# A change to a kernel

A Trainium2 kernel in Tile for eight cores. Each change is traced through the code before it is run; then its result is given, and at the end why.

## The inputs

From the reference program:

~~~python
D_MODEL = 1024
BATCH = 1
SEQ = 512
DEPTH = 2
CHUNK = 64
N_META = 16
N_MIXERS = 2
ATTN_WINDOW = 128
WINDOW_CHUNKS = ATTN_WINDOW // CHUNK
HEAD_DIM = 64
N_Q_HEADS = D_MODEL // HEAD_DIM
N_KV_HEADS = N_Q_HEADS // 4
GQA_GROUP = N_Q_HEADS // N_KV_HEADS
Q_DIM = N_Q_HEADS * HEAD_DIM
KV_DIM = N_KV_HEADS * HEAD_DIM
QKV_DIM = Q_DIM + 2 * KV_DIM
GLA_HEADS = 4
GLA_KEY_DIM = D_MODEL // 2
GLA_VAL_DIM = D_MODEL
GLA_DK = GLA_KEY_DIM // GLA_HEADS
GLA_DV = GLA_VAL_DIM // GLA_HEADS
GLA_GATE_RANK = 16
GLA_TAU = 16.0
GLA_IN_DIM = 2 * GLA_KEY_DIM + 2 * GLA_VAL_DIM + GLA_GATE_RANK
N_GROUPS = 4
EXPERTS_PER_GROUP = 4
N_EXPERTS = N_GROUPS * EXPERTS_PER_GROUP
TOP_K = 2
D_EXPERT = D_MODEL // 4
DEEPNORM_ALPHA = (2 * DEPTH) ** 0.25
DEEPNORM_BETA = (8 * DEPTH) ** -0.25
LN_EPS = 1e-5
RMS_EPS = 1e-6
N_ATTN_LAYERS = (DEPTH + 1) // 2
N_GLA_LAYERS = DEPTH // 2
kernel_name = "hybrid_swa_sink_gla_hier_moe_deepnorm"
_drawn_inputs = setup_float32
def setup_float32(seed: int = 0) -> dict:
    key = jax.random.key(0)
    ks = jax.random.split(key, 24)
    def w(k, shape, fan_in, gain=1.0):
        return jax.random.normal(k, shape, jnp.float32) * (fan_in ** -0.5) * gain
    na, ng = N_ATTN_LAYERS, N_GLA_LAYERS
    return {
        'x': jax.random.normal(ks[0], (BATCH, SEQ, D_MODEL), jnp.float32),
        'meta_tokens': jax.random.normal(ks[1], (N_META, D_MODEL), jnp.float32),
        'attn_w_in': w(ks[2], (na, D_MODEL, QKV_DIM), D_MODEL),
        'attn_sinks': 0.5 * jax.random.normal(ks[3], (na, N_Q_HEADS), jnp.float32),
        'attn_w_out': w(ks[4], (na, Q_DIM, D_MODEL), Q_DIM, DEEPNORM_BETA),
        'gla_w_in': w(ks[5], (ng, D_MODEL, GLA_IN_DIM), D_MODEL),
        'gla_w_gate_up': w(ks[6], (ng, GLA_GATE_RANK, GLA_KEY_DIM), GLA_GATE_RANK),
        'gla_b_gate': 0.1 * jax.random.normal(ks[7], (ng, GLA_KEY_DIM), jnp.float32),
        'gla_norm_g': 1.0 + 0.02 * jax.random.normal(ks[8], (ng, GLA_VAL_DIM), jnp.float32),
        'gla_w_out': w(ks[9], (ng, GLA_VAL_DIM, D_MODEL), GLA_VAL_DIM, DEEPNORM_BETA),
        'moe_w_group': w(ks[10], (DEPTH, D_MODEL, N_GROUPS), D_MODEL),
        'moe_b_group': 0.01 * jax.random.normal(ks[11], (DEPTH, N_GROUPS), jnp.float32),
        'moe_w_router': w(ks[12], (DEPTH, N_GROUPS, D_MODEL, EXPERTS_PER_GROUP), D_MODEL),
        'moe_b_router': 0.01 * jax.random.normal(ks[13], (DEPTH, N_GROUPS, EXPERTS_PER_GROUP), jnp.float32),
        'moe_w_gate': w(ks[14], (DEPTH, N_EXPERTS, D_MODEL, D_EXPERT), D_MODEL),
        'moe_w_up': w(ks[15], (DEPTH, N_EXPERTS, D_MODEL, D_EXPERT), D_MODEL),
        'moe_w_down': w(ks[16], (DEPTH, N_EXPERTS, D_EXPERT, D_MODEL), D_EXPERT, DEEPNORM_BETA),
        'ln_g': 1.0 + 0.02 * jax.random.normal(ks[17], (DEPTH, 2, D_MODEL), jnp.float32),
        'ln_b': 0.02 * jax.random.normal(ks[18], (DEPTH, 2, D_MODEL), jnp.float32),
    }
def setup_float32(seed=0):
    import zlib
    import numpy as np
    out = dict(_drawn_inputs(seed))
    spreads = {}
    factors = {'attn_sinks': 6.341,
     'gla_b_gate': 4.829,
     'gla_norm_g': 8.0,
     'moe_b_group': 5.502,
     'moe_b_router': 8.0}
    for name, (base, spread) in spreads.items():
        noise = np.random.default_rng([zlib.crc32(name.encode()), seed]).standard_normal(out[name].shape)
        drawn = base * np.exp(spread * noise) if base else spread * noise
        out[name] = __import__('jax').numpy.asarray(drawn.astype(out[name].dtype))
    for name, factor in factors.items():
        out[name] = (out[name] * factor).astype(out[name].dtype)
    return out
def setup_inputs():
    return {k: jnp.asarray(v).astype(jnp.bfloat16) for k, v in setup_float32(0).items()}
~~~

## The kernel

This version passes the check below. Parts that the changes do not touch are left out, as marked.

~~~python
# ... lines 1 to 3 stand in the diff
F32 = mybir.dt.float32
BF16 = mybir.dt.bfloat16
AF = mybir.ActivationFunctionType
ALU = mybir.AluOpType
AX = mybir.AxisListType
GROUPS = [list(range(8))]
D = 1024
KT = 8
T = 80
NM = 16
C = 20
ALPHA = 4.0 ** 0.25
LN_EPS = 1e-5
RMS_EPS = 1e-6
def input_shard_spec():
    return {}
def _tables():
# ... lines 21 to 25 left out
    dist = np.abs(qpos[:, :, None] - kpos[:, None, :])
    dist[:, :NM, NM:] = 1e9
    dist[0, :, T:] = 1e9
    m0 = np.zeros((8, 128, 2), np.float32)
    m0[0] = 1.0
    m0[:, NM:, 1] = 1.0
    m0[0, :, 1] = 1.0
    const = np.zeros((128, 3, 128), np.float32)
# ... lines 34 to 40 stand in the diff
    dist_t = nc.inline_tensor(dist_np, name="tab_dist")
    m0_t = nc.inline_tensor(m0_np, name="tab_m0")
    const_t = nc.inline_tensor(const_np, name="tab_const")
    slopes = [2.0 ** (-8.0 * (h + 1) / 16.0) for h in range(16)]
# ... lines 45 to 52 stand in the diff
        def mbank():
            return pm.tile([T, 512], F32, name="mx", tag="mx")
# ... lines 55 to 108 stand in the diff
            g_ = ap.tile([T, D], BF16, name=f"lng{i}")
            b_ = ap.tile([T, D], BF16, name=f"lnb{i}")
            sync(out=g_[:], in_=ins["ln_g"][i // 2, i % 2:i % 2 + 1, :].to_broadcast([T, D]))
            sync(out=b_[:], in_=ins["ln_b"][i // 2, i % 2:i % 2 + 1, :].to_broadcast([T, D]))
            lng_b[i] = g_
            lnb_b[i] = b_
        wg, wu, wd = {}, {}, {}
        def load_moe(i):
            pre = "s" if i else "t"
            for e in range(2):
                ts = []
                for j, (nm, kk) in enumerate((("moe_w_gate", KT), ("moe_w_up", KT), ("moe_w_down", 2))):
                    t = wp.tile([128, kk, 2048 // kk], BF16, name=f"m{i}{e}{j}", tag=f"{pre}{e * 3 + j}")
# ... lines 122 to 153 stand in the diff
        rb = ap.tile([T, 2, 2, 20], F32, name="rb")
        lnT = ap.tile([128, 76], F32, name="lnT")
        def setup_dve():
# ... lines 157 to 162 stand in the diff
                nc.gpsimd.tensor_tensor(out=gW[:, i], in0=wv[:, i], in1=gb, op=ALU.mult)
                nc.gpsimd.tensor_tensor(out=bW[:, i], in0=wv[:, i], in1=bb, op=ALU.mult)
                nc.vector.tensor_reduce(out=su[:, i, 0, :].rearrange("p (s n) -> p s n", n=4), in_=gW[:, i].rearrange("p s k n -> p s n k"), axis=AX.X, op=ALU.add)
                nc.vector.tensor_reduce(out=su[:, i, 1, :].rearrange("p (s n) -> p s n", n=4), in_=bW[:, i].rearrange("p s k n -> p s n k"), axis=AX.X, op=ALU.add)
            nc.vector.tensor_tensor(out=su[0:1, :, 1, :], in0=su[0:1, :, 1, :], in1=brow[:], op=ALU.add)
            return su
        def setup_pe(su):
            pb = bank([T, 80])
            nc.tensor.matmul(pb[:], lhsT=ones32[:, 0:T], rhs=su[:].rearrange("p i c n -> p (i c n)"), start=True, stop=True)
            nc.vector.tensor_copy(rb[:].rearrange("p i c n -> p (i c n)"), pb[:])
            pt = bank([128, 76], BF16)
            nc.tensor.transpose(pt[:], rows[:], identb[0:76, 0:76])
            nc.vector.tensor_copy(lnT[:], pt[:])
        def lg(idx, k):
            return lnT[:, idx * 8 + k:idx * 8 + k + 1]
        def lb(idx, k):
            return lnT[:, 32 + idx * 8 + k:33 + idx * 8 + k]
        def stats(mix):
            st = ap.tile([T, 2, 6], F32, name="ln_st")
            for n in range(2):
                nc.vector.bn_stats(out=st[:, n, :], in_=mix[n][:])
            mv = ap.tile([T, 2], F32, name="ln_mv")
            nc.vector.bn_aggr(out=mv[:], in_=st[:])
            rs = ap.tile([T, 1], F32, name="ln_rs")
# ... lines 187 to 195 stand in the diff
                nc.scalar.copy(r[:, n * 512:(n + 1) * 512], mix[n][:])
            return r
        def xhat(r, mv, rs, nmr):
            x = ap.tile([T, D], BF16, name="xhb")
# ... lines 200 to 209 stand in the diff
        def moe(i, mix, hout, after_dispatch, after_return):
# ... lines 211 to 235 stand in the diff
                nc.vector.tensor_reduce(out=gm[:], in_=lgt[:, 0:4], axis=AX.X, op=ALU.max)
                pen = mp.tile([T, 4], F32, name="pen")
                nc.vector.tensor_scalar(out=pen[:], in0=lgt[:, 0:4], scalar1=gm[:], scalar2=1.0, op0=ALU.is_ge, op1=ALU.subtract)
                em = mp.tile([T, 4, 4], F32, name="em")
                nc.vector.scalar_tensor_tensor(out=em[:], in0=pen[:, :, None].to_broadcast([T, 4, 4]), scalar=1e30, in1=lgt[:, 4:20].rearrange("p (g e) -> p g e", g=4), op0=ALU.mult, op1=ALU.add)
                emf = em[:].rearrange("p g e -> p (g e)")
                t8 = mp.tile([T, 8], F32, name="t8")
                nc.vector.max(out=t8[:], in_=emf)
# ... lines 244 to 250 stand in the diff
                iv = iota1[:].rearrange("p (s e) c -> p e s c", e=2)
                pv = posm[:].rearrange("p (s e) -> p e s", e=2)
                for e in range(2):
# ... lines 254 to 267 stand in the diff
                    for e in range(2):
                        cc.wait_inc(cc.sems[e], incs[e], acquire=[rcv[:, e]])
                ngm = mp.tile([T, 2], F32, name="ngm")
                nc.vector.tensor_scalar_mul(ngm[:, 0:1], gm[:], -1.0)
                nc.vector.tensor_scalar_mul(ngm[:, 1:2], t8[:, 0:1], -1.0)
                eg = mp.tile([T, 4], F32, name="eg")
                gs = mp.tile([T, 1], F32, name="gs")
# ... lines 275 to 288 left out
                for e in range(2):
                    nc.vector.tensor_tensor(out=dq[:, e].rearrange("p (s c) -> p s c", s=8), in0=dsp[:, e, :, 0:16], in1=wv[:, e, :, None].to_broadcast([T, 8, 16]), op=ALU.mult)
                    nc.vector.tensor_tensor(out=dq2[:, e].rearrange("p (s c) -> p s c", s=8), in0=dsp[:, e, :, 16:C], in1=wv[:, e, :, None].to_broadcast([T, 8, C - 16]), op=ALU.mult)
                pt = bank([128, 3, T], BF16)
                for e in range(2):
                    nc.tensor.transpose(pt[:, e, :], dq[:, e, :], identb[0:T, 0:T])
                nc.tensor.transpose(pt[0:64, 2, :], dq2[:].rearrange("p e c -> p (e c)"), identb[0:T, 0:T])
# ... lines 296 to 302 stand in the diff
                z2 = mp.tile([64, D], BF16, name=f"z2{i}")
                for e in range(2):
                    ha = mp.tile([128, 2, 128], BF16, name="ha", bufs=2)
                    hc = mp.tile([128, 2, 32], BF16, name="hc", bufs=2)
                    for ft in range(2):
                        pgt = bank([128, 8, C])
                        put = bank([128, 8, C])
# ... lines 310 to 319 left out
                    for n in range(2):
                        s = slice(n * 512, (n + 1) * 512)
                        pa = bank([128, 512])
                        pb = bank([64, 512])
                        for ft in range(2):
                            nc.tensor.matmul(pa[:], lhsT=ha[:, ft], rhs=wd[i, e][:, ft, s], start=(ft == 0), stop=(ft == 1))
                        for ft in range(2):
# ... lines 327 to 333 stand in the diff
                        o = slice(e * 32, e * 32 + 32)
                        a = cc.remote_dma_broadcast_einops(z1[:, e, :], y1[:, e, :], remote_sem=cc.sems[e], rearrange="R (S a) f -> S (R a) f", sizes={"a": 16})
                        b = cc.remote_dma_broadcast_einops(z2[o, :], y2[o, :], remote_sem=cc.sems[e], rearrange="R (S a) f -> S (R a) f", sizes={"a": 4})
                        incs.append(a + b)
                    cc.wait_inc(cc.sems[0], incs[0], acquire=[z1[:, 0, :], z2[0:32, :]])
# ... lines 339 to 344 stand in the diff
                    s = slice(n * 512, (n + 1) * 512)
                    nc.tensor.matmul(out[n][:], lhsT=dwT[:, 1, :], rhs=z1[:, 1, s], start=False, stop=False)
                    last = nc.tensor.matmul(out[n][:], lhsT=dwT[0:64, 2, :], rhs=z2[:, s], start=False, stop=True)
                after_return(last)
                return out
        def after(dmas, inst):
            for d in dmas:
                tc.add_manual_dep(d.ins, inst.ins.name, mybir.DependencyInfo(mybir.DependencyClass.Sync, mybir.DependencyReason.DATA), reason="bulk load behind the exchange")
# ... lines 353 to 358 stand in the diff
            for k in range(4):
                kk = q * 4 + k
                nc.tensor.transpose(pb[:, k, 0:T], xm[:, kk * 128:(kk + 1) * 128], identb[0:T, 0:T])
                nc.tensor.transpose(pb[:, k, T:144], xp[:, kk * 128:(kk + 1) * 128], identb[0:64, 0:64])
            if q == 0:
                nc.vector.tensor_copy(xT[:, 0:4, :], pb[:])
            else:
# ... lines 366 to 374 stand in the diff
                nc.tensor.matmul(pk[:], lhsT=wK[:, k, j * 128:(j + 1) * 128], rhs=xT[:, k, :], start=(k == 0), stop=(k == KT - 1))
            for b in range(2):
# ... lines 377 to 389 stand in the diff
        rden = at.tile([T, 16], F32, name="rden")
# ... lines 391 to 434 stand in the diff
            ov = osb[:].rearrange("p h d -> p (h d)")
            for j in range(2):
                k = q * 2 + j
                nc.tensor.transpose(pb[:, j, :], ov[:, k * 128:(k + 1) * 128], identb[0:T, 0:T])
            nc.vector.tensor_copy(oT[:, q * 2:q * 2 + 2], pb[:])
# ... lines 440 to 460 stand in the diff
        gw = {}
        giw = ins["gla_w_in"][0]
        def gated_cols(lo, n, name, inst):
            w = wp.tile([128, KT, n], BF16, name=name, tag=name)
            d = sync(out=w[:], in_=giw[:, lo:lo + n].rearrange("(k p) n -> p k n", p=128))
            after([d], inst)
            gw[name] = w
        w_gu = ap.tile([16, 512], BF16, name="w_gu")
# ... lines 469 to 506 stand in the diff
                for k in range(KT):
                    nc.tensor.matmul(p[:, h, :], lhsT=w[:, k, h * 128:(h + 1) * 128], rhs=hT[:, k, :], start=(k == 0), stop=(k == KT - 1))
            return p
        def proj_tok(w):
            p = bank([T, 512])
            for k in range(KT):
                nc.tensor.matmul(p[:], lhsT=hT[:, k, :], rhs=w[:, k, :], start=(k == 0), stop=(k == KT - 1))
# ... lines 514 to 574 left out
        pq2 = proj_T(gw["gq"], 4)
        qd = gp.tile([128, 4, T], BF16, name="qd")
        nc.vector.scalar_tensor_tensor(out=qd[:], in0=pq2[:], scalar=128.0 ** -0.5, in1=edec[:], op0=ALU.mult, op1=ALU.mult)
        pA = bank([T, 4, T])
        for h in range(4):
            nc.tensor.matmul(pA[:, h, :], lhsT=kib[:, h, :], rhs=qd[:, h, :], start=True, stop=True)
        aT = gp.tile([T, 4, T], BF16, name="aT")
# ... lines 582 to 588 stand in the diff
        nc.gpsimd.memset(stb[:, 0, :], 0.0)
        nc.scalar.copy(stb[:, 1, :], msr[:, 0, 0:128])
        for j in range(1, 7):
            prev = stt[:, j, :] if j > 1 else msr[:, 0, 0:128]
            nc.vector.scalar_tensor_tensor(out=stt[:, j + 1, :], in0=prev, scalar=dr[:, j:j + 1], in1=msr[:, j, 0:128], op0=ALU.mult, op1=ALU.add)
            nc.scalar.copy(stb[:, j + 1, :], stt[:, j + 1, :])
# ... lines 595 to 607 stand in the diff
        for q in range(2):
            po = bank([128, 2, 2, T])
            for hh in range(2):
# ... lines 611 to 641 stand in the diff
        u = fp.tile([T, D], F32, name="u")
        for n in range(2):
            s = slice(n * 512, (n + 1) * 512)
            nc.vector.scalar_tensor_tensor(out=u[:, s], in0=y2[n][:], scalar=mv[:, 0:1], in1=lng_b[3][:, s], op0=ALU.subtract, op1=ALU.mult)
            nc.vector.scalar_tensor_tensor(out=fin[:, s], in0=u[:, s], scalar=rs[:], in1=lnb_b[3][:, s], op0=ALU.mult, op1=ALU.add)
        allo = [fp.tile([64, 8, 512], BF16, name=f"allo{n}") for n in range(2)]
        with tc.collective(replica_groups=GROUPS, shared_outs=[a[:] for a in allo], sems=2) as cc:
            incs = [cc.remote_dma_broadcast_einops(allo[n][:], fin[NM:T, n * 512:(n + 1) * 512], remote_sem=cc.sems[n], repeat="R p f -> S p R f") for n in range(2)]
# ... lines 650 to 654 left out
~~~

## The check

Each version is built for the chip and then run in the instruction-level simulator with its race detector on. The run must end, and the outputs must be finite and agree with the reference within bounds. A version can fail by a data race, a semaphore race, a deadlock, NaN or inf, wrong values, a read of memory that it has not written, or a refusal by the build. The simulator fills memory that was never written with NaN and refuses most reads of bytes that still belong to an earlier tile. Tile gives a tile its slot at its first write; tiles of one tag take their slots in the order in which the code first writes them, while other ready work may be reordered; a deadlock over slots is found when the kernel is built. The race detector takes semaphore waits and drains, with what follows from them, as order. Queue order serves between TensorE's matmuls and transposes, except in the row-tile case below; on another engine it does not order a compute instruction's write after an earlier compute instruction's read, whatever the distance. It also counts as data races, when nothing orders them, two engines on one PSUM bank and 32-partition quadrant, reads included; two matmuls from different row tiles of one tiling mode into one bank and quadrant; and two Pool instructions in which different Q7 cores both read or both write the same 16 partitions, the cores being counted from each operand's start partition. A wait on an engine's compute instruction covers its earlier compute instructions. Most reads of SBUF or PSUM bytes last written under another tensor's name are refused, padding included.

## Change 1, to the kernel above

~~~diff
--- before.py
+++ after.py
@@ -1,3 +1,4 @@
+import ml_dtypes
 import numpy as np
 import concourse.bass as bass
 from concourse import mybir
@@ -34,7 +35,7 @@
     const[:, 0] = np.eye(128)
     const[:, 1] = np.triu(np.ones((128, 128)), 1)
     const[:, 2] = np.triu(np.ones((128, 128)), 0)
-    return dist.astype(np.float32), m0, const
+    return dist.astype(np.float32), m0, const.astype(ml_dtypes.bfloat16)
 def kernel(tc, ins, outs):
     nc = tc.nc
     dist_np, m0_np, const_np = _tables()
@@ -45,8 +46,10 @@
     with (
         tc.tile_pool(name="wts", bufs=1) as wp,
         tc.tile_pool(name="act", bufs=1) as ap,
-        tc.tile_pool(name="ps", bufs=6, space=bass.MemoryType.PSUM) as pp,
+        tc.tile_pool(name="ps", bufs=5, space=bass.MemoryType.PSUM) as pp,
         tc.tile_pool(name="psm", bufs=2, space=bass.MemoryType.PSUM) as pm,
+        tc.tile_pool(name="psw", bufs=1, space=bass.MemoryType.PSUM) as pw,
+        tc.manual_schedule(),
     ):
         def bank(shape, dt=F32):
             return pp.tile(shape, dt, name="bk", tag="bk")
@@ -55,54 +58,62 @@
         pid = nc.sync.partition_id()
         prev0 = ((pid + 7) % 8) * 64
         sync = nc.sync.dma_start
+        def cols(src, lo, n, name, tag=None):
+            w = wp.tile([128, KT, n], BF16, name=name, tag=tag or name)
+            sync(out=w[:], in_=src[:, lo:lo + n].rearrange("(k p) n -> p k n", p=128))
+            return w
+        warm_in = ap.tile([128, 512], BF16, name="warm_in")
+        nc.vector.memset(warm_in[:], 0.0)
+        warm_out = pw.tile([128, 512], F32, name="warm_out")
+        def warm(n):
+            for _ in range(n):
+                nc.tensor.matmul(warm_out[:], lhsT=warm_in[:, 0:128], rhs=warm_in[:], start=True, stop=True)
+        awi = ins["attn_w_in"][0]
         xm = ap.tile([T, D], BF16, name="xm")
         xp = ap.tile([64, D], BF16, name="xp")
         dist = ap.tile([T, 144], F32, name="dist")
         m0 = ap.tile([128, 2], F32, name="m0")
-        cst = ap.tile([128, 3, 128], F32, name="cst")
+        cstb = ap.tile([128, 3, 128], BF16, name="cstb")
         sinkb = ap.tile([T, 16], BF16, name="sinkb")
-        nc.scalar.dma_start(out=cst[:], in_=const_t[:, :, :])
+        nc.scalar.dma_start(out=cstb[:], in_=const_t[:, :, :])
         nc.scalar.dma_start(out=xm[0:NM, :], in_=ins["meta_tokens"][:, :])
         nc.scalar.dma_start(out=sinkb[:], in_=ins["attn_sinks"][0:1, :].to_broadcast([T, 16]))
+        wK = cols(awi, 1024, 256, "wK", "s0")
         sync(out=xm[NM:T, :], in_=ins["x"][0, bass.ds(pid * 64, 64), :])
         sync(out=xp[:], in_=ins["x"][0, bass.ds(prev0, 64), :])
-        def cols(src, lo, n, name, tag=None):
-            w = wp.tile([128, KT, n], BF16, name=name, tag=tag or name)
-            sync(out=w[:], in_=src[:, lo:lo + n].rearrange("(k p) n -> p k n", p=128))
-            return w
-        awi = ins["attn_w_in"][0]
-        wK = cols(awi, 1024, 256, "wK", "s0")
         sync(out=dist[:], in_=dist_t[bass.ds(pid, 1), :, :].rearrange("o p k -> (o p) k"))
         wV = cols(awi, 1280, 256, "wV", "s1")
-        wQ = [cols(awi, 0, 256, "wQ0", "s2")]
+        wQ = [cols(awi, 0, 256, "wQ0", "s2"), cols(awi, 256, 256, "wQ1", "s3")]
         sync(out=m0[:], in_=m0_t[bass.ds(pid, 1), :, :].rearrange("o p k -> (o p) k"))
-        wr = ap.tile([128, 2, 5, 32], BF16, name="wr")
-        sync(out=wr[:, :, 0, :], in_=ins["moe_w_group"].rearrange("i (p k) n -> p i (k n)", p=128))
-        for i in range(2):
-            sync(out=wr[:, i, 1:5, :], in_=ins["moe_w_router"][i].rearrange("g (p k) n -> p g (k n)", p=128))
-        wQ.append(cols(awi, 256, 256, "wQ1", "s3"))
-        g8 = ap.tile([128, 2, 2, 8], BF16, name="g8")
-        sync(out=g8[:, 0], in_=ins["ln_g"][:, 0, :].rearrange("i (p k) -> p i k", p=128))
-        sync(out=g8[:, 1], in_=ins["ln_b"][:, 0, :].rearrange("i (p k) -> p i k", p=128))
-        brow = ap.tile([1, 2, 20], BF16, name="brow")
-        sync(out=brow[:, :, 0:4], in_=ins["moe_b_group"][None, :, :])
-        sync(out=brow[:, :, 4:20], in_=ins["moe_b_router"].rearrange("i g e -> i (g e)")[None, :, :])
-        rows = ap.tile([76, 128], BF16, name="rows")
-        sync(out=rows[0:32, :], in_=ins["ln_g"].rearrange("i j (k p) -> (i j k) p", p=128))
-        sync(out=rows[32:64, :], in_=ins["ln_b"].rearrange("i j (k p) -> (i j k) p", p=128))
-        sync(out=rows[64:72, :], in_=ins["gla_norm_g"].rearrange("i (k p) -> (i k) p", p=128))
-        sync(out=rows[72:76, :], in_=ins["gla_b_gate"].rearrange("i (k p) -> (i k) p", p=128))
         for q in range(2, 4):
             wQ.append(cols(awi, q * 256, 256, f"wQ{q}", f"s{q + 2}"))
-        wAO = []
         def load_rows(src, name):
             out = []
             for q in range(4):
                 w = wp.tile([128, 2, D], BF16, name=f"{name}{q}", tag=f"ao{q}")
-                sync(out=w[:], in_=src[q * 256:(q + 1) * 256, :].rearrange("(k p) n -> p k n", p=128))
+                d = sync(out=w[:], in_=src[q * 256:(q + 1) * 256, :].rearrange("(k p) n -> p k n", p=128))
                 out.append(w)
-            return out
-        wAO = load_rows(ins["attn_w_out"][0], "wAO")
+                if q == 0:
+                    first = d
+            return out, first
+        wAO, _ = load_rows(ins["attn_w_out"][0], "wAO")
+        wr = ap.tile([128, 2, 5, 32], BF16, name="wr")
+        g8 = ap.tile([128, 2, 2, 8], BF16, name="g8")
+        brow = ap.tile([1, 2, 20], BF16, name="brow")
+        rows = ap.tile([76, 128], BF16, name="rows")
+        pool_loads = [
+            lambda: nc.gpsimd.dma_start(out=wr[:, :, 0, :], in_=ins["moe_w_group"].rearrange("i (p k) n -> p i (k n)", p=128)),
+            lambda: nc.gpsimd.dma_start(out=wr[:, 0, 1:5, :], in_=ins["moe_w_router"][0].rearrange("g (p k) n -> p g (k n)", p=128)),
+            lambda: nc.gpsimd.dma_start(out=wr[:, 1, 1:5, :], in_=ins["moe_w_router"][1].rearrange("g (p k) n -> p g (k n)", p=128)),
+            lambda: nc.gpsimd.dma_start(out=g8[:, 0], in_=ins["ln_g"][:, 0, :].rearrange("i (p k) -> p i k", p=128)),
+            lambda: nc.gpsimd.dma_start(out=g8[:, 1], in_=ins["ln_b"][:, 0, :].rearrange("i (p k) -> p i k", p=128)),
+            lambda: nc.gpsimd.dma_start(out=brow[:, :, 0:4], in_=ins["moe_b_group"][None, :, :]),
+            lambda: nc.gpsimd.dma_start(out=brow[:, :, 4:20], in_=ins["moe_b_router"].rearrange("i g e -> i (g e)")[None, :, :]),
+            lambda: nc.gpsimd.dma_start(out=rows[0:32, :], in_=ins["ln_g"].rearrange("i j (k p) -> (i j k) p", p=128)),
+            lambda: nc.gpsimd.dma_start(out=rows[32:64, :], in_=ins["ln_b"].rearrange("i j (k p) -> (i j k) p", p=128)),
+            lambda: nc.gpsimd.dma_start(out=rows[64:72, :], in_=ins["gla_norm_g"].rearrange("i (k p) -> (i k) p", p=128)),
+            lambda: nc.gpsimd.dma_start(out=rows[72:76, :], in_=ins["gla_b_gate"].rearrange("i (k p) -> (i k) p", p=128)),
+        ]
         lng_b = [None] * 4
         lnb_b = [None] * 4
         def load_ln(i):
@@ -122,32 +133,30 @@
                     sync(out=t[:], in_=ins[nm][i, bass.ds(pid * 2 + e, 1), :, :].rearrange("o (k p) f -> p (o k) f", p=128))
                     ts.append(t)
                 wg[i, e], wu[i, e], wd[i, e] = ts
+        load_ln(0)
         load_moe(0)
-        load_ln(0)
-        load_ln(1)
-        ident = cst[:, 0, :]
-        identb = ap.tile([128, 128], BF16, name="identb")
-        nc.vector.tensor_copy(identb[:], cst[:, 0, :])
-        ustrict = ap.tile([T, T], BF16, name="ustrict")
-        nc.gpsimd.tensor_copy(ustrict[:], cst[0:T, 1, 0:T])
-        iota1 = ap.tile([T, 16, C], F32, name="iota1")
-        nc.gpsimd.iota(iota1[:], pattern=[[0, 16], [1, C]], base=1, channel_multiplier=0, allow_small_or_imprecise_dtypes=True)
-        ones32 = ap.tile([128, 128], F32, name="ones32")
-        nc.gpsimd.memset(ones32[:], 1.0)
-        onesb = ap.tile([128, 128], BF16, name="onesb")
-        nc.gpsimd.memset(onesb[:], 1.0)
-        neghalf = ap.tile([128, 4 * T], F32, name="neghalf")
-        nc.gpsimd.memset(neghalf[:], -0.5)
+        identb = cstb[:, 0, :]
+        ustrict = cstb[0:T, 1, 0:T]
+        dum = ap.tile([1, 2], F32, name="dum")
+        nc.gpsimd.memset(dum[:], 0.0)
         alI = ap.tile([T, T], F32, name="alI")
-        nc.gpsimd.tensor_scalar(out=alI[:], in0=cst[0:T, 0, 0:T], scalar1=ALPHA, scalar2=None, op0=ALU.mult)
+        nc.gpsimd.tensor_scalar(out=alI[:], in0=cstb[0:T, 0, 0:T], scalar1=ALPHA, scalar2=None, op0=ALU.mult)
         alH = ap.tile([T, T], BF16, name="alH")
         nc.gpsimd.tensor_copy(alH[:], alI[:])
         alL = ap.tile([T, T], BF16, name="alL")
         nc.gpsimd.tensor_tensor(out=alL[:], in0=alI[:], in1=alH[:], op=ALU.subtract)
+        pool_loads[0]()
+        pool_loads[1]()
+        pool_loads[3]()
+        pool_loads[4]()
+        pool_loads[2]()
+        cst = ap.tile([128, 3, 128], F32, name="cst")
+        ident = cst[:, 0, :]
+        iota1 = ap.tile([T, 16, C], F32, name="iota1")
+        ones32 = ap.tile([128, 128], F32, name="ones32")
+        onesb = ap.tile([128, 128], BF16, name="onesb")
+        neghalf = ap.tile([128, 4], F32, name="neghalf")
         sink = ap.tile([T, 16], F32, name="sink")
-        nc.vector.tensor_copy(sink[:], sinkb[:])
-        dum = ap.tile([1, 2], F32, name="dum")
-        nc.gpsimd.memset(dum[:], 0.0)
         def preload(func):
             nc.scalar.activation(out=dum[:, 1:2], in_=dum[:, 0:1], func=func)
         gW = ap.tile([128, 2, 5, 8, 4], F32, name="gW")
@@ -157,6 +166,10 @@
             wv = wr[:].rearrange("p i s (k n) -> p i s k n", n=4)
             bW = ap.tile([128, 2, 5, 8, 4], F32, name="bW")
             su = ap.tile([128, 2, 2, 20], F32, name="su")
+            nc.gpsimd.memset(ones32[:], 1.0)
+            nc.gpsimd.memset(onesb[:], 1.0)
+            nc.gpsimd.memset(neghalf[:], -0.5)
+            nc.gpsimd.iota(iota1[:], pattern=[[0, 16], [1, C]], base=1, channel_multiplier=0, allow_small_or_imprecise_dtypes=True)
             for i in range(2):
                 gb = g8[:, 0, i, None, :, None].to_broadcast([128, 5, 8, 4])
                 bb = g8[:, 1, i, None, :, None].to_broadcast([128, 5, 8, 4])
@@ -187,9 +200,11 @@
             ve = ap.tile([T, 1], F32, name="ln_ve")
             nc.vector.tensor_scalar(out=ve[:], in0=mv[:, 1:2], scalar1=LN_EPS, scalar2=None, op0=ALU.add)
             nc.gpsimd.tensor_tensor(out=rs[:], in0=ve[:], in1=neghalf[0:T, 0:1], op=ALU.pow)
+            return mv, rs
+        def neg_mean(mv, rs):
             nmr = ap.tile([T, 1], F32, name="ln_nmr")
             nc.vector.scalar_tensor_tensor(out=nmr[:], in0=mv[:, 0:1], scalar=-1.0, in1=rs[:], op0=ALU.mult, op1=ALU.mult)
-            return mv, rs, nmr
+            return nmr
         def copy_r(mix):
             r = ap.tile([T, D], F32, name="ln_r")
             for n in range(2):
@@ -200,10 +215,14 @@
             nc.vector.tensor_scalar(out=x[:, 0:512], in0=r[:, 0:512], scalar1=mv[:, 0:1], scalar2=rs[:], op0=ALU.subtract, op1=ALU.mult)
             nc.scalar.activation(out=x[:, 512:1024], in_=r[:, 512:1024], func=AF.Identity, scale=rs[:], bias=nmr[:])
             return x
-        def full_h(idx, r, mv, rs, out):
-            nc.gpsimd.tensor_scalar(out=out[:], in0=r[:], scalar1=mv[:, 0:1], scalar2=rs[:], op0=ALU.subtract, op1=ALU.mult)
-            nc.gpsimd.tensor_tensor(out=out[:], in0=out[:], in1=lng_b[idx][:], op=ALU.mult)
-            nc.gpsimd.tensor_tensor(out=out[:], in0=out[:], in1=lnb_b[idx][:], op=ALU.add)
+        def center(idx, r, mv):
+            for n in range(2):
+                s = slice(n * 512, (n + 1) * 512)
+                nc.vector.scalar_tensor_tensor(out=r[:, s], in0=r[:, s], scalar=mv[:, 0:1], in1=lng_b[idx][:, s], op0=ALU.subtract, op1=ALU.mult)
+        def finish_h(idx, r, rs, out):
+            for n in range(2):
+                s = slice(n * 512, (n + 1) * 512)
+                nc.vector.scalar_tensor_tensor(out=out[:, s], in0=r[:, s], scalar=rs[:], in1=lnb_b[idx][:, s], op0=ALU.mult, op1=ALU.add)
         def residual(mix, h):
             for n in range(2):
                 nc.tensor.matmul(mix[n][:], lhsT=alI[:], rhs=h[:, n * 512:(n + 1) * 512], start=True, stop=False)
@@ -211,25 +230,29 @@
             idx = 2 * i
             with tc.tile_pool(name=f"moe{i}", bufs=1, reuse_waits="tile") as mp:
                 r = copy_r(mix)
-                mv, rs, nmr = stats(mix)
+                mv, rs = stats(mix)
+                warm(4)
                 xt = mp.tile([128, KT, T], F32, name="xt")
+                u = mp.tile([T, D], F32, name="u")
                 rv = r[:].rearrange("t (p k) -> t p k", k=8)
                 for q in range(2):
                     pb = bank([128, 4, T])
                     for k in range(4):
                         nc.tensor.transpose(pb[:, k, :], rv[:, :, q * 4 + k], ident[0:T, 0:T])
-                    if q == 0:
-                        nc.scalar.copy(xt[:, 0:4, :], pb[:])
-                    else:
-                        nc.vector.tensor_copy(xt[:, 4:8, :], pb[:])
+                    nc.scalar.copy(xt[:, q * 4:q * 4 + 4, :], pb[:])
+                warm(2)
+                for n in range(2):
+                    s = slice(n * 512, (n + 1) * 512)
+                    nc.vector.scalar_tensor_tensor(out=u[:, s], in0=r[:, s], scalar=mv[:, 0:1], in1=lng_b[idx][:, s], op0=ALU.subtract, op1=ALU.mult)
                 pl = bank([T, 20])
                 for k in range(KT):
                     nc.tensor.matmul(pl[:].rearrange("p (s n) -> p s n", n=4), lhsT=xt[:, k, :], rhs=gW[:, i, :, k, :], start=(k == 0), stop=(k == KT - 1))
+                warm(4)
+                nmr = neg_mean(mv, rs)
                 c1 = mp.tile([T, 20], F32, name="c1")
                 nc.vector.scalar_tensor_tensor(out=c1[:], in0=rb[:, i, 0, :], scalar=nmr[:], in1=rb[:, i, 1, :], op0=ALU.mult, op1=ALU.add)
                 xb = ap.tile([T, D], BF16, name="xhb")
-                nc.scalar.activation(out=xb[:, 512:1024], in_=r[:, 512:1024], func=AF.Identity, scale=rs[:], bias=nmr[:])
-                nc.scalar.activation(out=xb[:, 0:512], in_=r[:, 0:512], func=AF.Identity, scale=rs[:], bias=nmr[:])
+                finish_h(idx, u, rs, xb)
                 lgt = mp.tile([T, 20], F32, name="lgt")
                 nc.vector.scalar_tensor_tensor(out=lgt[:], in0=pl[:], scalar=rs[:], in1=c1[:], op0=ALU.mult, op1=ALU.add)
                 gm = mp.tile([T, 1], F32, name="gm")
@@ -244,7 +267,8 @@
                 sel = mp.tile([T, 16], BF16, name="sel")
                 nc.vector.tensor_scalar(out=sel[:], in0=emf, scalar1=t8[:, 1:2], scalar2=m0[0:T, 1:2], op0=ALU.is_ge, op1=ALU.mult)
                 pq = bank([T, 16])
-                nc.tensor.matmul(pq[:], lhsT=ustrict[:], rhs=sel[:], start=True, stop=True)
+                nc.tensor.matmul(pq[:], lhsT=ustrict, rhs=sel[:], start=True, stop=True)
+                warm(3)
                 posm = mp.tile([T, 16], F32, name="posm")
                 nc.vector.scalar_tensor_tensor(out=posm[:], in0=pq[:], scalar=1.0, in1=sel[:], op0=ALU.add, op1=ALU.mult)
                 dsp = mp.tile([T, 2, 8, C], BF16, name="dsp")
@@ -254,14 +278,17 @@
                     nc.vector.tensor_tensor(out=dsp[:, e], in0=iv[:, e], in1=pv[:, e, :, None].to_broadcast([T, 8, C]), op=ALU.is_equal)
                 snd = mp.tile([128, 2, 8, KT, C], BF16, name="snd")
                 rcv = mp.tile([128, 2, 8, KT, C], BF16, name=f"rcv{i}")
+                snv = snd[:].rearrange("p e s k c -> p e k s c")
                 for e in range(2):
-                    for k in range(KT):
-                        pg = bank([128, 8, C])
-                        nc.tensor.matmul(pg[:].rearrange("p s c -> p (s c)"), lhsT=xb[:, k * 128:(k + 1) * 128], rhs=dsp[:, e].rearrange("p s c -> p (s c)"), start=True, stop=True)
-                        if k % 2 == 0:
-                            nc.scalar.activation(out=snd[:, e, :, k, :], in_=pg[:], func=AF.Identity, scale=lg(idx, k), bias=lb(idx, k))
+                    for j, (lo, hi) in enumerate(((0, 3), (3, 6), (6, 8))):
+                        pg = bank([128, 3, 8 * C])
+                        for k in range(lo, hi):
+                            nc.tensor.matmul(pg[:, k - lo, :], lhsT=xb[:, k * 128:(k + 1) * 128], rhs=dsp[:, e].rearrange("p s c -> p (s c)"), start=True, stop=True)
+                        src = pg[:, 0:hi - lo, :].rearrange("p k (s c) -> p k s c", c=C)
+                        if (e + j) % 2 == 0:
+                            nc.scalar.copy(snv[:, e, lo:hi], src)
                         else:
-                            nc.vector.tensor_scalar(out=snd[:, e, :, k, :], in0=pg[:], scalar1=lg(idx, k), scalar2=lb(idx, k), op0=ALU.mult, op1=ALU.add)
+                            nc.vector.tensor_copy(snv[:, e, lo:hi], src)
                 f = "p s k c -> p s (k c)"
                 with tc.collective(replica_groups=GROUPS, shared_outs=[rcv[:]], sems=2) as cc:
                     incs = [cc.remote_dma_broadcast_einops(rcv[:, e].rearrange(f), snd[:, e].rearrange(f), remote_sem=cc.sems[e], rearrange="R p S f -> S p R f") for e in range(2)]
@@ -296,7 +323,8 @@
                 dwT = mp.tile([128, 3, T], BF16, name="dwT")
                 nc.vector.tensor_copy(dwT[:, 0:2, :], pt[:, 0:2, :])
                 nc.vector.tensor_copy(dwT[0:64, 2, :], pt[0:64, 2, :])
-                full_h(idx, r, mv, rs, hout)
+                finish_h(idx, u, rs, hout)
+                warm(6)
                 y1 = mp.tile([128, 2, D], BF16, name="y1")
                 y2 = mp.tile([64, D], BF16, name="y2")
                 z1 = mp.tile([128, 2, D], BF16, name=f"z1{i}")
@@ -327,7 +355,7 @@
                             nc.tensor.matmul(pb[o, :], lhsT=hc[:, ft], rhs=wd[i, e][:, ft, s], start=(ft == 0), stop=(ft == 1))
                         nc.vector.tensor_copy(y1[:, e, s], pa[:])
                         nc.scalar.copy(y2[o, s], pb[o, :])
-                preload(AF.Exp)
+                preload(AF.Ln)
                 with tc.collective(replica_groups=GROUPS, shared_outs=[z1[:], z2[:]], sems=2) as cc:
                     incs = []
                     for e in range(2):
@@ -339,6 +367,7 @@
                     cc.wait_inc(cc.sems[1], incs[1], acquire=[z1[:, 1, :], z2[32:64, :]])
                 out = [mbank(), mbank()]
                 residual(out, hout)
+                warm(2)
                 for n in range(2):
                     nc.tensor.matmul(out[n][:], lhsT=dwT[:, 0, :], rhs=z1[:, 0, n * 512:(n + 1) * 512], start=False, stop=False)
                 for n in range(2):
@@ -353,6 +382,8 @@
         attn_cm = tc.tile_pool(name="attn", bufs=1, reuse_waits="tile")
         at = attn_cm.__enter__()
         preload(AF.Exp)
+        warm(8)
+        nc.vector.tensor_copy(sink[:], sinkb[:])
         xT = at.tile([128, KT, 144], BF16, name="xT")
         for q in range(2):
             pb = bank([128, 4, 144], BF16)
@@ -366,9 +397,14 @@
                 nc.scalar.copy(xT[:, 4:8, :], pb[:])
         bias = at.tile([T, 16, 144], F32, name="bias")
         for h in range(16):
-            nc.gpsimd.tensor_scalar(out=bias[:, h, :], in0=dist[:], scalar1=-slopes[h], scalar2=None, op0=ALU.mult)
+            eng = nc.vector if h < 5 else nc.gpsimd
+            eng.tensor_scalar(out=bias[:, h, :], in0=dist[:], scalar1=-slopes[h], scalar2=None, op0=ALU.mult)
+            if h >= 9 and h < 15:
+                pool_loads[h - 4]()
+        warm(2)
         kT = at.tile([128, 4, 144], BF16, name="kT")
-        v = at.tile([72, 2, 256], BF16, name="v")
+        v = at.tile([72, 2, 4, 65], BF16, name="v")
+        nc.gpsimd.memset(v[:, :, :, 64:65], 1.0)
         for j in range(2):
             pk = bank([128, 144])
             for k in range(KT):
@@ -377,13 +413,12 @@
                 src = pk[b * 64:b * 64 + 64, :]
                 nc.vector.tensor_copy(kT[0:64, 2 * j + b, :], src)
                 nc.scalar.copy(kT[64:128, 2 * j + b, :], src)
-        pv = bank([72, 2, 256])
+        pv = bank([72, 2, 4, 64])
         for b in range(2):
             for k in range(KT):
-                nc.tensor.matmul(pv[:, b, :], lhsT=xT[:, k, b * 72:(b + 1) * 72], rhs=wV[:, k, :], start=(k == 0), stop=(k == KT - 1))
-        nc.vector.tensor_copy(v[:], pv[:])
+                nc.tensor.matmul(pv[:, b], lhsT=xT[:, k, b * 72:(b + 1) * 72], rhs=wV[:, k, :], start=(k == 0), stop=(k == KT - 1))
+        nc.vector.tensor_copy(v[:, :, :, 0:64], pv[:])
         prob = at.tile([T, 16, 144], BF16, name="prob")
-        sums = at.tile([T, 16], F32, name="sums")
         mx = at.tile([T, 16], F32, name="mx")
         negm = at.tile([T, 16], F32, name="negm")
         es = at.tile([T, 16], F32, name="es")
@@ -391,44 +426,47 @@
         pT = at.tile([72, 16, 2, T], BF16, name="pT")
         osb = at.tile([T, 16, 64], BF16, name="osb")
         oT = at.tile([128, KT, T], BF16, name="oT")
-        def scores(q):
+        qTs = {}
+        def queries(q):
             pq = bank([128, 2, T])
             for m in range(2):
                 for k in range(KT):
                     nc.tensor.matmul(pq[:, m, :], lhsT=wQ[q][:, k, m * 128:(m + 1) * 128], rhs=xT[:, k, 0:T], start=(k == 0), stop=(k == KT - 1))
-            qT = at.tile([128, 2, T], BF16, name="qT", bufs=2)
-            nc.scalar.activation(out=qT[:], in_=pq[:], func=AF.Copy, scale=0.125)
+            qTs[q] = at.tile([128, 2, T], BF16, name="qT", bufs=3)
+            nc.scalar.activation(out=qTs[q][:], in_=pq[:], func=AF.Copy, scale=0.125)
+        def scores(q):
             gs = slice(q * 4, q * 4 + 4)
             sb = at.tile([T, 4, 144], F32, name="sb", bufs=2)
             for half in range(2):
                 ps = bank([T, 2, 144])
                 o = slice(half * 64, half * 64 + 64)
                 for jj in range(2):
-                    nc.tensor.matmul(ps[:, jj, :], lhsT=qT[o, jj, :], rhs=kT[o, q, :], start=True, stop=True)
+                    nc.tensor.matmul(ps[:, jj, :], lhsT=qTs[q][o, jj, :], rhs=kT[o, q, :], start=True, stop=True)
                 for jj in range(2):
                     h = q * 4 + half + 2 * jj
                     nc.vector.tensor_tensor_reduce(out=sb[:, half + 2 * jj, :], in0=ps[:, jj, :], in1=bias[:, h, :], scale=1.0, scalar=sink[:, h:h + 1], op0=ALU.add, op1=ALU.max, accum_out=mx[:, h:h + 1])
             nc.vector.tensor_scalar_mul(negm[:, gs], mx[:, gs], -1.0)
             for hh in range(4):
                 h = q * 4 + hh
-                nc.scalar.activation(out=prob[:, h, :], in_=sb[:, hh, :], func=AF.Exp, bias=negm[:, h:h + 1], accum_out=sums[:, h:h + 1])
+                nc.scalar.activation(out=prob[:, h, :], in_=sb[:, hh, :], func=AF.Exp, bias=negm[:, h:h + 1])
             nc.vector.tensor_tensor(out=es[:, gs], in0=sink[:, gs], in1=negm[:, gs], op=ALU.add)
             nc.scalar.activation(out=es[:, gs], in_=es[:, gs], func=AF.Exp)
-            nc.vector.tensor_tensor(out=rden[:, gs], in0=es[:, gs], in1=sums[:, gs], op=ALU.add)
-            nc.vector.reciprocal(rden[:, gs], rden[:, gs])
-        def values(q):
+        def flip(q):
             pb = bank([72, 4, 2, T], BF16)
             for hh in range(4):
                 for b in range(2):
                     nc.tensor.transpose(pb[:, hh, b, :], prob[:, q * 4 + hh, b * 72:(b + 1) * 72], identb[0:T, 0:T])
             nc.vector.tensor_copy(pT[:, q * 4:q * 4 + 2], pb[:, 0:2])
             nc.scalar.copy(pT[:, q * 4 + 2:q * 4 + 4], pb[:, 2:4])
-            po = bank([T, 4, 64])
+        def values(q):
+            po = bank([T, 4, 65])
             for hh in range(4):
                 for b in range(2):
-                    nc.tensor.matmul(po[:, hh, :], lhsT=pT[:, q * 4 + hh, b, :], rhs=v[:, b, q * 64:q * 64 + 64], start=(b == 0), stop=(b == 1))
+                    nc.tensor.matmul(po[:, hh, :], lhsT=pT[:, q * 4 + hh, b, :], rhs=v[:, b, q, :], start=(b == 0), stop=(b == 1))
             gs = slice(q * 4, q * 4 + 4)
-            nc.vector.tensor_tensor(out=osb[:, gs, :], in0=po[:], in1=rden[:, gs, None].to_broadcast([T, 4, 64]), op=ALU.mult)
+            nc.vector.tensor_tensor(out=rden[:, gs], in0=es[:, gs], in1=po[:, :, 64], op=ALU.add)
+            nc.vector.reciprocal(rden[:, gs], rden[:, gs])
+            nc.vector.tensor_tensor(out=osb[:, gs, :], in0=po[:, :, 0:64], in1=rden[:, gs, None].to_broadcast([T, 4, 64]), op=ALU.mult)
         mix = [mbank(), mbank()]
         def project(q):
             pb = bank([128, 2, T], BF16)
@@ -440,21 +478,32 @@
             for n in range(2):
                 for j in range(2):
                     nc.tensor.matmul(mix[n][:], lhsT=oT[:, q * 2 + j, :], rhs=wAO[q][:, j, n * 512:(n + 1) * 512], start=False, stop=(q == 3 and j == 1))
-        scores(0)
-        su = setup_dve()
-        scores(1)
-        values(0)
-        setup_pe(su)
-        scores(2)
-        values(1)
-        scores(3)
-        values(2)
+        queries(0)
         for n in range(2):
             for w, st_ in ((alH, True), (alL, False)):
                 nc.tensor.matmul(mix[n][:], lhsT=w[:], rhs=xm[:, n * 512:(n + 1) * 512], start=st_, stop=False)
+        scores(0)
+        queries(1)
+        warm(2)
+        su = setup_dve()
+        scores(1)
+        flip(0)
+        queries(2)
+        warm(2)
+        scores(2)
+        values(0)
+        flip(1)
+        queries(3)
+        setup_pe(su)
+        nc.gpsimd.tensor_copy(cst[:], cstb[:])
+        scores(3)
+        values(1)
         project(0)
+        flip(2)
+        values(2)
+        project(1)
+        flip(3)
         values(3)
-        project(1)
         project(2)
         project(3)
         attn_cm.__exit__(None, None, None)
@@ -469,38 +518,46 @@
         w_gu32 = ap.tile([16, 512], F32, name="w_gu32")
         def load_gla1(inst):
             gated_cols(3072, 16, "gl", inst)
-            after([sync(out=w_gu[:], in_=ins["gla_w_gate_up"][0])], inst)
+            sync(out=w_gu[:], in_=ins["gla_w_gate_up"][0])
             gated_cols(512, 512, "gk", inst)
             gated_cols(1024, 512, "gv0", inst)
             gated_cols(1536, 512, "gv1", inst)
+            load_ln(1)
         def load_gla2(inst):
             gated_cols(0, 512, "gq", inst)
             gated_cols(2048, 512, "gr0", inst)
             gated_cols(2560, 512, "gr1", inst)
-            gw["go"] = load_rows(ins["gla_w_out"][0], "wGO")
+        def load_gla3(inst):
+            gw["go"], d = load_rows(ins["gla_w_out"][0], "wGO")
+            after([d], inst)
+            load_ln(2)
+            load_moe(1)
+            load_ln(3)
         h1 = ap.tile([T, D], F32, name="h1")
         y = moe(0, mix, h1, load_gla1, load_gla2)
-        nc.gpsimd.tensor_copy(w_gu32[:], w_gu[:])
         h2 = ap.tile([T, D], F32, name="h2")
         r = copy_r(y)
-        mv, rs, nmr = stats(y)
+        mv, rs = stats(y)
+        nmr = neg_mean(mv, rs)
         xb = xhat(r, mv, rs, nmr)
+        warm(5)
+        nc.gpsimd.tensor_copy(w_gu32[:], w_gu[:])
         gla_cm = tc.tile_pool(name="gla", bufs=1, reuse_waits="tile")
         gp = gla_cm.__enter__()
         hT = gp.tile([128, KT, T], BF16, name="hT")
         pb = bank([128, KT, T], BF16)
         for k in range(KT):
             nc.tensor.transpose(pb[:, k, :], xb[:, k * 128:(k + 1) * 128], identb[0:T, 0:T])
+        warm(3)
         for k in range(KT):
-            if k % 2 == 0:
+            if k in (0, 2, 4, 5, 7):
                 nc.vector.tensor_scalar(out=hT[:, k, :], in0=pb[:, k, :], scalar1=lg(1, k), scalar2=lb(1, k), op0=ALU.mult, op1=ALU.add)
             else:
                 nc.scalar.activation(out=hT[:, k, :], in_=pb[:, k, :], func=AF.Identity, scale=lg(1, k), bias=lb(1, k))
-        full_h(1, r, mv, rs, h2)
         smask = gp.tile([128, T], F32, name="smask")
-        nc.vector.tensor_copy(smask[:], ones32[:, 0:T])
-        nc.vector.tensor_copy(smask[:, NM:NM + 1], m0[:, 0:1])
-        caus = cst[0:T, 2, 0:T]
+        nc.gpsimd.memset(smask[:], 1.0)
+        nc.gpsimd.tensor_copy(smask[:, NM:NM + 1], m0[:, 0:1])
+        caus = cstb[0:T, 2, 0:T]
         def proj_T(w, n):
             p = bank([128, n, T])
             for h in range(n):
@@ -582,7 +639,6 @@
         nc.vector.scalar_tensor_tensor(out=aT[:], in0=pA[:], scalar=3e38, in1=caus[:, None, :].to_broadcast([T, 4, T]), op0=ALU.min, op1=ALU.mult)
         dr = gp.tile([128, 8], F32, name="dr")
         nc.scalar.activation(out=dr[:], in_=msr32[:, :, 64], func=AF.Exp, scale=1.0 / 16)
-        preload(AF.Silu)
         stt = gp.tile([128, 8, 128], F32, name="stt")
         stb = gp.tile([128, 8, 128], BF16, name="stb")
         stg = gp.tile([128, 8, 128], BF16, name="stg")
@@ -595,13 +651,20 @@
         with tc.collective(replica_groups=GROUPS, shared_outs=[stg[:]], sems=1) as cc:
             inc = cc.remote_dma_broadcast_einops(stg[:], stb[:], remote_sem=cc.sems[0], rearrange="R p S f -> S p R f")
             cc.wait_inc(cc.sems[0], inc, acquire=[stg[:]])
+        preload(AF.Silu)
+        center(1, r, mv)
+        finish_h(1, r, rs, h2)
         gate = gp.tile([128, 8, T], F32, name="gate")
         for n in range(2):
             pr = proj_T(gw[f"gr{n}"], 4)
             nc.scalar.activation(out=gate[:, n * 4:n * 4 + 4, :], in_=pr[:], func=AF.Silu)
-            nc.gpsimd.tensor_tensor(out=gate[:, n * 4:n * 4 + 4, :], in0=gate[:, n * 4:n * 4 + 4, :], in1=lnT[:, 64 + n * 4:68 + n * 4, None].to_broadcast([128, 4, T]), op=ALU.mult)
+            nc.vector.tensor_tensor(out=gate[:, n * 4:n * 4 + 4, :], in0=gate[:, n * 4:n * 4 + 4, :], in1=lnT[:, 64 + n * 4:68 + n * 4, None].to_broadcast([128, 4, T]), op=ALU.mult)
+        preload(AF.Ln)
         mix2 = [mbank(), mbank()]
         residual(mix2, h2)
+        warm(3)
+        eps = gp.tile([128, 1], F32, name="eps")
+        nc.gpsimd.memset(eps[:], RMS_EPS)
         sq = gp.tile([128, 4, 2, T], BF16, name="sq")
         u0 = gp.tile([128, 4, 2, T], F32, name="u0")
         pos = []
@@ -611,31 +674,30 @@
                 h = q * 2 + hh
                 for j in range(2):
                     nc.tensor.matmul(po[:, hh, j, :], lhsT=vt[:, h * 256 + j * 128:h * 256 + (j + 1) * 128], rhs=aT[:, h, :], start=True, stop=False)
-                    nc.tensor.matmul(po[:, hh, j, :], lhsT=stg[:, 2 * h + j, :], rhs=qd[:, h, :], start=False, stop=True)
+                    lm = nc.tensor.matmul(po[:, hh, j, :], lhsT=stg[:, 2 * h + j, :], rhs=qd[:, h, :], start=False, stop=True)
             nc.scalar.activation(out=sq[:, 2 * q:2 * q + 2], in_=po[:], func=AF.Square)
             nc.vector.tensor_tensor(out=u0[:, 2 * q:2 * q + 2], in0=po[:], in1=gate[:].rearrange("p (h j) t -> p h j t", j=2)[:, 2 * q:2 * q + 2], op=ALU.mult)
+            if q == 0:
+                load_gla3(lm)
         og = gp.tile([128, 4, 2, T], BF16, name="og")
         ms = gp.tile([128, 4, T], F32, name="ms")
+        warm(2)
         for q in range(2):
             pss = bank([128, 2, T])
             hs = slice(2 * q, 2 * q + 2)
             for j in range(2):
                 nc.tensor.matmul(pss[:], lhsT=onesb[:], rhs=sq[:, hs, j, :], start=(j == 0), stop=(j == 1))
-            nc.vector.tensor_scalar(out=ms[:, hs, :], in0=pss[:], scalar1=1.0 / 256, scalar2=RMS_EPS, op0=ALU.mult, op1=ALU.add)
-            nc.gpsimd.tensor_tensor(out=ms[:, hs, :], in0=ms[:, hs, :], in1=neghalf[:, 0:2 * T].rearrange("p (h t) -> p h t", h=2), op=ALU.pow)
+            nc.scalar.activation(out=ms[:, hs, :], in_=pss[:], func=AF.Ln, scale=1.0 / 256, bias=eps[:])
+            nc.scalar.activation(out=ms[:, hs, :], in_=ms[:, hs, :], func=AF.Exp, scale=-0.5)
             nc.vector.tensor_tensor(out=og[:, hs], in0=u0[:, hs], in1=ms[:, hs, None, :].to_broadcast([128, 2, 2, T]), op=ALU.mult)
-        preload(AF.Exp)
-        last = None
+        warm(3)
         for n in range(2):
             for k in range(KT):
-                last = nc.tensor.matmul(mix2[n][:], lhsT=og[:, k // 2, k % 2, :], rhs=gw["go"][k // 2][:, k % 2, n * 512:(n + 1) * 512], start=False, stop=(k == KT - 1))
+                nc.tensor.matmul(mix2[n][:], lhsT=og[:, k // 2, k % 2, :], rhs=gw["go"][k // 2][:, k % 2, n * 512:(n + 1) * 512], start=False, stop=(k == KT - 1))
         gla_cm.__exit__(None, None, None)
-        load_ln(2)
-        load_moe(1)
-        load_ln(3)
         h3 = ap.tile([T, D], F32, name="h1")
         y2 = moe(1, mix2, h3, lambda i_: None, lambda i_: None)
-        mv, rs, nmr = stats(y2)
+        mv, rs = stats(y2)
         fin_cm = tc.tile_pool(name="finp", bufs=1, reuse_waits="tile")
         fp = fin_cm.__enter__()
         fin = fp.tile([T, D], BF16, name="fin")
~~~

### Trace

**1. Hunks in order.**
- `_tables` returns `const` as bf16.
- Pools: `ps` 6 to 5 banks, new `psw` with 1, and `tc.manual_schedule()`.
- Loads: `cstb` bf16, `warm_in`, `warm_out`, `warm(n)`. `wr`, `g8`, `brow` and `rows` move to Pool lambdas. `load_rows` returns a pair.
- `identb` and `ustrict` become views of `cstb`. `cst` is filled later and `neghalf` narrows to 4 columns. Memsets move into `setup_dve`.
- `stats` splits off `neg_mean`; `full_h` becomes `center` plus `finish_h`.
- moe: new `u`; `xb` holds the full normalized h; dispatch uses three banks per expert.
- Attention: `v` gains a ones column, `queries` and `flip` are split out, `sums` goes, phases are reordered.
- GLA: `smask`, `caus`, gate multiply, rms by Ln/Exp, `load_gla3`, new preloads.

**2. PSUM capacity.** Banks: 5 + 2 + 1 = 8, and the Trainium skill gives 8 per partition. `warm_out` is [128,512] F32 = 2048 bytes, one bank. `pg` [128,3,160] F32 = 1920 bytes; `po` [T,4,65] = 1040; `pv` [72,2,4,64] = 2048. All fit.

**3. Can five `bk` slots jam with queues held in written order?** A slot is freed by its readers, so a jam needs a reader written after a tile that waits for that slot. `queries` reads `pq` at once, each `ps` is read inside its half, `flip` copies `pb` directly, and `values` ends with the read of `po`. The experts hold `pgt` and `put`, then `pa` and `pb`. In `project` the visible copy frees `pb` before the next allocation. At most a few tiles are open, and no printed reader waits for a later tile.

**4. `mx` slots.** Attention's `mix` takes both. `copy_r(mix)` and `stats(mix)` read them early in moe, before `out = [mbank(), mbank()]`. `y` is read by `copy_r(y)` and `stats(y)` before `mix2`, and `mix2` by moe(1) before its `out`. The `alH`/`alL` start matmuls now precede `scores(0)`. Nothing else writes those banks before `project(0)`, whose matmuls have `start=False`. With `warm_out` in its own bank, no `start=True` there clears the sums.

**5. Pool loads.** Indices 0, 1, 3, 4 and 2 are issued first. Then h = 9..14 gives `h - 4` = 5..10. All eleven run once, before `setup_dve` reads `wr`, `g8` and `brow` and before `setup_pe` reads `rows`. No load transposes, so SWDGE is legal.

**6. Late constants: is `ident` read before `cst` exists?** `nc.gpsimd.tensor_copy(cst[:], cstb[:])` follows `setup_pe(su)`. The first read of `ident` is moe(0)'s transposes, later. `ones32` is set in `setup_dve` before `setup_pe`; `neghalf` before the first `stats`, whose only printed use is column 0. `identb` and `ustrict` are views of `cstb`, loaded by DMA; 0 and 1 are exact in bf16. `alI` is computed in F32 from it.

**7. Attention arithmetic.** `v[:, :, :, 64:65]` gets 1.0 from Pool and 0:64 from Vector, covering all 65. Column 64 of `po` sums the bf16 `prob` over both key blocks, and `es` adds the sink. That normalizes by the weights actually used. `rden` takes one PSUM input. `qT` has three slots: the fourth write, `queries(3)`, comes after `scores(0)` used slot 0. `pv[:, b]` is [72,4,64] against a flat 256-column `rhs`: counts agree and the region is contiguous, though the passing code usually reshaped to equal ranks. The Trainium skill does not say whether the builder requires that.

**8. Scores halves use K=64 row tiles at 0 and 64.** Each half takes its own `ps`, and a slot is reused only after its readers. The two row tiles do not meet in one bank.

**9. moe normalization.** `u = (r - mean)*g`, then `finish_h` gives `u*rs + b`, the layer norm. `xb` carries it, so dispatch drops `lg`/`lb`. Empty slots used to hold the bias and now hold 0; the combine weight is built from `dsp`, so they carry no weight. Trips (0,3), (3,6), (6,8): the last writes two sections and reads `0:2`; k 0..7 are all written in `snd`. `u` survives until `finish_h(idx, u, rs, hout)`.

**10. GLA residual.** `r` from `copy_r(y)` and `mv`, `rs` from `stats(y)` live until `center(1, r, mv)` and `finish_h`. The next tiles of those tags come in moe(1), after them. `xhat` reads raw `r` earlier, and the in-place `center` is ordered after it by Tile's write-after-read tracking. `lng_b[1]` is loaded by `load_gla1`. Lines 514 to 574 are left out, so reassignment of these names there cannot be seen.

**11. Sync queue: can a gated load block one needed to satisfy its gate?** `load_gla2` brings `gq`, `gr0`, `gr1` before `load_gla3`, whose gate `lm` is a q=0 matmul using `stg`, `qd`, `vt`, `aT`. None needs `go`, `lng_b[2]` or `load_moe(1)`. The `ao` tags were freed by `project(3)`, the `s` tags by attention. No cycle in the printed lines.

**12. `caus` and `smask`.** `caus` is bf16 in a Vector `in1`, which is legal. A matmul use in the left-out lines cannot be judged. `smask` is written entirely, then column 16, by Pool on the same partitions.

**13. RMS.** `ms = exp(-0.5*ln(x/256 + eps))` is the inverse root. `eps[:]` is memset before its read, and the argument is positive.

**14. `preload(AF.Ln)`: what is its input?** `nc.gpsimd.memset(dum[:], 0.0)` is the only writer of `dum[:, 0:1]`. Exp(0) = 1 and Silu(0) = 0 were finite; Ln(0) is minus infinity, written to `dum[:, 1:2]`. No printed line reads that column, so no output takes it. The Trainium skill says ±0 goes to a per-function special result, without giving Ln's. Whether an unread infinity fails depends on the finiteness check; the stated requirement names outputs. This remains open.

**15. Space.** The moe pool gains `u` at 4 KiB; `ap` gains about 1 KiB net. A rough sum of the printed tiles is about 190 KiB per partition against 208, though left-out tiles keep that total from being exact.

**16. Weighing.** Slots, writers and arithmetic close. The riskiest new read is `ident`, closed by `nc.gpsimd.tensor_copy(cst[:], cstb[:])` before moe. Two doubts remain: Ln of zero in the dummy tile, which would be met first as an infinity on the way, and the flat-against-3D matmul operand, as a refusal. The forecast is a pass, with E as the main alternative.

Verdict before the run: it passes the check (chance of passing: 60 in 100).

### Result

The version produced NaN or inf.

~~~text
concourse.bass_interp.WorkerFailure: Worker process crashed during simulation: 1 (exit code 1), 2 (exit code 1), 3 (exit code 1), 4 (exit code 1), 5 (exit code 1), 6 (exit code 1), 7 (exit code 1), 8 (exit code 1)
Worker 1 raised bass_rust.NonfiniteError: dt.float32@dum_169_set:[[2, 1], [1, 1]]_acted has 1 nonfinite elements, 100%
(The other workers' errors are in this exception's `raised`, and on stderr.)
~~~

## Trying a fix

Step 14 found this fault. The message's `dum_169_set` is `dum`; its single nonfinite element is the Ln(0) that `preload(AF.Ln)` writes to `dum[:, 1:2]`. Intermediates are therefore checked too. One seed of 1.0 mends both printed Ln preloads and keeps Exp and Silu finite.

~~~diff
--- before.py
+++ after.py
@@ -139,5 +139,5 @@
         ustrict = cstb[0:T, 1, 0:T]
         dum = ap.tile([1, 2], F32, name="dum")
-        nc.gpsimd.memset(dum[:], 0.0)
+        nc.gpsimd.memset(dum[:], 1.0)
         alI = ap.tile([T, T], F32, name="alI")
         nc.gpsimd.tensor_scalar(out=alI[:], in0=cstb[0:T, 0, 0:T], scalar1=ALPHA, scalar2=None, op0=ALU.mult)
~~~

With a seed of 1.0, Ln gives about 0, Exp about 2.718 and Silu about 0.731, so every printed preload writes a finite number and none of them feeds an output. The patch adds no tile, write or wait, so space and order stay as they were. The remaining risk is a second fault in the GLA part or the second moe, which the early stop may have hidden. Chance of passing: 80 in 100.

The patched version passed the check.

The run confirms that seeding `dum` with 1.0 clears the failure and that the check finds no second fault behind it; the patched version was not run on a chip. The patch removes the infinity itself, adds no order and gives up no part of the change. No printed line reads `dum[:, 1:2]`, so on the printed lines neither the infinity nor the new seed reaches an output.

## Why change 1 failed

The rule comes from the run: the simulator refuses a nonfinite value that an ACTIVATE computes (the message's `_acted`), whether or not anything reads it. Before the change the same zero seed was harmless, because the printed preloads used Exp and Silu, which give 1 and 0 there.

On a chip only the checker objects: an ACTIVATE maps ±0 to a special result per function, and the value would lie unread in `dum`.

The trace in hindsight. Step 14 had the exact value, then left the point open on the ground that "the stated requirement names outputs". The check does ask for finite outputs, but its list of failures has "NaN or inf" without limiting it to outputs. With both `nc.gpsimd.memset(dum[:], 0.0)` and `preload(AF.Ln)` printed, that wording made a failure the better forecast. Step 16 then ranked a certain infinity below a pass.

Step 1 lists "new preloads" under GLA only; the diff also changes `preload(AF.Exp)` to `preload(AF.Ln)` inside `moe`, which comes earlier.

The second doubt, in step 7, the flat 256-column `rhs` against `pv[:, b]`, is a line that the patched version keeps, so the build accepts it.

Step 15's "about 1 KiB net" for `ap` is too high, without bearing on the result: `cstb` and `warm_in` add 768 and 1024 bytes per partition, while `identb`, `ustrict` and the narrower `neghalf` give back 256, 160 and 1264, which leaves about 0.1 KiB.

To carry over. When a table preload on a dummy tile changes its function, evaluate the new function at the value that fills the dummy: under this simulator, an infinity that an ACTIVATE computes fails the run, even in an unread scratch element.
